# A change to a kernel

A Trainium2 kernel in Tile. Each change is traced through the code before it is run; then its result is given, and at the end why.

## The inputs

From the reference program:

~~~python
D_MODEL = 1024
BATCH = 1
SEQ = 512
DEPTH = 2
N_HEADS = 16
HEAD_DIM = D_MODEL // N_HEADS
D_FF = -(-8 * D_MODEL // (3 * 256)) * 256
N_A_LAYERS = DEPTH // 2
N_B_LAYERS = DEPTH - N_A_LAYERS
BLOCK = 128
ROPE_THETA = 10000.0
NORM_EPS = 1e-6
DILATED_BRANCHES = ((128, 1), (512, 4), (2048, 16))
DEPTH_2 = 1
HG_HEADS = 4
HG_KDIM = 128
HG_VDIM = 128
HG_KWIDTH = HG_HEADS * HG_KDIM
HG_WIDTH = HG_HEADS * HG_VDIM
DA_HEADS = 4
DA_HEAD_DIM = 64
DA_WIDTH = DA_HEADS * 2 * DA_HEAD_DIM
MIX_WIDTH = HG_WIDTH + DA_WIDTH
IN_SIZES = (HG_KWIDTH, HG_KWIDTH, HG_WIDTH, HG_WIDTH, DA_WIDTH, DA_WIDTH, DA_WIDTH)
IN_WIDTH = sum(IN_SIZES)
D_FF_2 = -(-8 * D_MODEL // (3 * 256)) * 256
CHUNK = 64
Q_BLOCK = 128
EPS = 1e-6
N_MOD = 6
_drawn_inputs = setup_inputs
def setup_inputs(seed=0):
    out = dict(first_inputs(seed))
    for name, value in second_inputs(seed + 1).items():
        if name != "x":
            out[name + "_2"] = value
    return out
def setup_inputs(seed=0):
    import zlib
    import numpy as np
    out = dict(_drawn_inputs(seed))
    spreads = {}
    factors = {'norm_mix': 3.272,
     'norm_kv': 8.0,
     'norm_ffn': 2.922,
     'norm_final': 2.708,
     'b_ada_2': 4.443,
     'norm1_w_2': 7.539,
     'hgrn_gnorm_w_2': 8.0,
     'diff_lambda_k1_2': 4.634,
     'diff_lambda_q2_2': 64.0,
     'diff_lambda_k2_2': 64.0,
     'diff_subln_w_2': 64.0,
     'norm2_w_2': 8.0,
     'final_norm_w_2': 7.678}
    for name, (base, spread) in spreads.items():
        noise = np.random.default_rng([zlib.crc32(name.encode()), seed]).standard_normal(out[name].shape)
        drawn = base * np.exp(spread * noise) if base else spread * noise
        out[name] = __import__('jax').numpy.asarray(drawn.astype(out[name].dtype))
    for name, factor in factors.items():
        out[name] = (out[name] * factor).astype(out[name].dtype)
    return out
~~~

## The kernel

This version passes the check below. Parts that the changes do not touch are left out, as marked.

~~~python
import math
from contextlib import ExitStack
import numpy as np
import concourse.bass as bass
import concourse.tile as tile
from concourse import mybir
from concourse._compat import with_exitstack
FT = mybir.dt.float32
FR = mybir.dt.float32r
U8 = mybir.dt.uint8
I32 = mybir.dt.int32
AF = mybir.ActivationFunctionType
OP = mybir.AluOpType
P = 128
T = 512
D = 1024
KT = 8
NTB = 4
FF = 2816
NF = FF // P
HALF = NF // 2
EPS = 1e-6
NEG = -1.0e30
UNIT = 16
LATE = 2
ORDER2 = (0, 1, 2, 3, 4, 5, 6, 7)
LAT = 0.2
RAWBUFS = 2
QKBUFS = 2
VEC = {}
# ... lines 31 to 36 left out
NVEC = _o
CST = {"tri": 0, "nones": 1, "mask0": 2, "ident": 3}
def weight_plan():
    tiles = []
    gains = {}
    def gain(name, width, i0):
        for hu in range(i0 // 8, len(tiles) // 8):
            gains[hu] = (name, width)
    def form_a(name, m_list, nk=KT, k0=0, c0=0):
        for m in m_list:
            for k in range(nk):
                tiles.append((name, (k0 + k) * P, c0 + m * P))
    def form_b(name, c0):
        for k in range(KT):
            for j in range(4):
                tiles.append((name, k * P, c0 + j * P))
    def pair_k(name, ca, cb):
        for k in range(KT):
            for c in (ca, cb):
                tiles.append((name, k * P, c))
    def out_proj(name, order):
        for ks in (order[:KT - LATE], order[KT - LATE:]):
            for m in range(KT):
                for k in ks:
                    tiles.append((name, k * P, m * P))
    def ffn(g, u, d):
        for half in range(2):
            for f in range(half * HALF, (half + 1) * HALF):
                form_a(g, [f])
                form_a(u, [f])
            form_a(d, range(8), nk=HALF, k0=half * HALF)
# ... lines 68 to 103 left out
PLAN, GAINS = weight_plan()
NTILES = len(PLAN)
NUNITS = -(-NTILES // UNIT)
class Core:
    def __init__(self, nc):
        self.nc = nc
        self.pe_t = 0.0
        self.act_t = 0.0
        self.dve_t = 0.0
        self.flags = {}
        self.free = list(range(8))
        self.held = []
        self.threads = []
    def mm(self, out, lhsT, rhs, start, stop, n=512, group=True):
        self.nc.tensor.matmul(out, lhsT, rhs, start=start, stop=stop, skip_group_check=not group)
        self.pe_t += n / 2400.0 * (4 if rhs.dtype == FT else 1) + 0.003
    def tr(self, out, in_, ident):
        self.nc.tensor.transpose(out, in_, ident)
        self.pe_t += 0.11
    def act(self, out, in_, func, n=512, **kw):
        self.nc.scalar.activation(out, in_, func, **kw)
        extra = sum(0.09 for k in ("scale", "bias", "accum_out") if k in kw and not isinstance(kw[k], float))
        self.act_t = max(self.act_t, self.pe_t) + n / 1200.0 + 0.06 + extra
        return self.act_t + LAT
    def _dve(self, n, rate):
        self.dve_t = max(self.dve_t, self.pe_t) + n / rate + 0.07
        return self.dve_t + LAT
    def tt(self, out, a, b, op, n=512):
        self.nc.vector.tensor_tensor(out, a, b, op)
        return self._dve(n, 960.0)
    def ts(self, out, a, s1, s2, op0, op1=None, n=512, fast=True):
        if op1 is None:
            self.nc.vector.tensor_scalar(out, a, s1, None, op0)
        else:
            self.nc.vector.tensor_scalar(out, a, s1, s2, op0, op1)
        return self._dve(n, 1920.0 if fast else 960.0)
    def stt(self, out, a, s, b, op0, op1, n=512):
        self.nc.vector.scalar_tensor_tensor(out, a, s, b, op0, op1)
        return self._dve(n, 960.0)
    def now(self):
        return self.pe_t + LAT
    def set(self, flag, t=0.0):
        self.flags[flag] = t
    def get(self, *flags):
        for f in flags:
            if f not in self.flags:
                yield f
        t = max(self.flags[f] for f in flags)
        if t > self.pe_t:
            yield t
    def alloc(self, n=1):
        if len(self.free) < n:
            yield lambda: len(self.free) >= n
        got, self.free = self.free[:n], self.free[n:]
        return got
    def reserve(self, banks):
        self.held = [b for b in banks if b not in self.free]
        self.free = [b for b in self.free if b not in banks]
    def release(self, banks):
        self.free += [b for b in banks if b not in self.held]
        self.held = [b for b in self.held if b not in banks]
    def spawn(self, gen, prio=10):
        th = [prio, len(self.threads), gen, None, 0.0]
        self.threads.append(th)
    def run(self, main):
        self.spawn(main, 1000)
        live = self.threads
        while live:
            ready = []
            for th in live:
                c = th[3]
                if c is None or (c in self.flags if isinstance(c, str) else c()):
                    ready.append(th)
            assert ready, ([(th[0], th[3]) for th in live], self.free)
            now = [th for th in ready if th[4] <= self.pe_t]
            if now:
                th = min(now, key=lambda q: (q[0], q[1]))
            else:
                th = min(ready, key=lambda q: q[4])
                self.pe_t = th[4]
# ... lines 184 to 189 left out
            if isinstance(r, (int, float)):
                th[4] = r
            else:
                th[3] = r
@with_exitstack
def kernel_body(ctx: ExitStack, tc, wst, wada, xT, vec, cst, rope, bias1, alibi, hmask, out):
    nc = tc.nc
    E = Core(nc)
    ctx.enter_context(tc.manual_schedule())
    persist = ctx.enter_context(tc.tile_pool(name="persist", bufs=1))
    wpool = ctx.enter_context(tc.tile_pool(name="wpool", bufs=3))
    tmp = ctx.enter_context(tc.tile_pool(name="tmp", bufs=2))
    psum = ctx.enter_context(tc.tile_pool(name="psum", bufs=1, space=bass.MemoryType.PSUM))
    ps = psum.tile([P, 8, 512], FT, name="ps")
    h = persist.tile([P, KT, T], FT, name="h")
    xh = persist.tile([P, KT, T], FR, name="xh")
    xl = persist.tile([P, KT, T], FR, name="xl")
    vt = persist.tile([P, NVEC], FT, name="vt")
    ident = persist.tile([P, P], FT, name="ident")
    cr = persist.tile([P, 4, P], FR, name="cr")
    ones = persist.tile([P, 1], FT, name="ones")
    mod = persist.tile([P, 48], FT, name="mod")
    sc = persist.tile([P, KT], FT, name="sc")
    acc = persist.tile([P, T], FT, name="acc")
    acc2 = persist.tile([P, T], FT, name="acc2")
    rb = persist.tile([P, T], FT, name="rb")
    rc = persist.tile([P, 4, NTB], FT, name="rc")
    gv = persist.tile([P, 64], FT, name="gv")
    def V(name, k=0, n=1):
        o, _ = VEC[name]
        return vt[:, o + k:o + k + n]
    def C(name):
        return cr[:, CST[name], :]
    raw, half_hi, half_lo = {}, {}, {}
    state = {"loaded": 0, "prepped": 0, "i": 0}
    NHALF = -(-NTILES // 8)
    def load_unit(split=1):
        u = state["loaded"]
        t = wpool.tile([P, UNIT * P], FT, name="wraw", bufs=RAWBUFS)
        n = min(UNIT, NTILES - u * UNIT) * P
        s = n // split
        for i in range(split):
            nc.sync.dma_start(t[:, i * s:(i + 1) * s], wst[u, :, i * s:(i + 1) * s])
        raw[u] = t
        state["loaded"] += 1
    def prep_half(split=1):
# ... lines 236 to 240 left out
        hi = wpool.tile([P, 1024], FR, name="whi")
        lo = wpool.tile([P, 1024], FR, name="wlo")
        g = GAINS.get(hu)
        if g is None:
            s = n // split
            for i in range(split):
                c = slice(i * s, (i + 1) * s)
                E.act(hi[:, c], src[:, c], AF.Copy, n=s)
                E.tt(lo[:, c], src[:, c], hi[:, c].bitcast(FT), OP.subtract, n=s)
        else:
            name, w = g
            for i in range(n // w):
                k = PLAN[t0 + i * (w // P)][1] // P
                c = slice(i * w, (i + 1) * w)
                E.act(hi[:, c], src[:, c], AF.Copy, scale=V(name, k), n=w)
                E.stt(lo[:, c], src[:, c], V(name, k), hi[:, c].bitcast(FT), OP.mult, OP.subtract, n=w)
        half_hi[hu], half_lo[hu] = hi, lo
        state["prepped"] += 1
    def wtile(i, n=1, look=2):
        hu = i // 8
        while state["prepped"] <= min(hu + look, NHALF - 1):
            while state["loaded"] <= min(state["prepped"] // 2 + RAWBUFS - 1, NUNITS - 1):
                load_unit()
            prep_half()
        o = (i % 8) * P
        return half_hi[hu][:, o:o + n * P], half_lo[hu][:, o:o + n * P]
    def take(n):
        i = state["i"]
        state["i"] += n
        return i
    def skip_to_unit():
        state["i"] = -(-state["i"] // UNIT) * UNIT
    def xs(k):
        return xh[:, k, :], xl[:, k, :]
    def mm3(o, w, x, first, last):
        E.mm(o, w[0], x[0], first, False)
        E.mm(o, w[0], x[1], False, False)
        E.mm(o, w[1], x[0], False, last)
    def gemm_a(bank, i0, x=xs, nk=KT, stride=1, look=2, hook=None, need=None):
        for k in range(nk):
            if need:
                yield from E.get(f"{need}{k}")
            mm3(ps[:, bank, :], wtile(i0 + k * stride, look=look), x(k), k == 0, k == nk - 1)
            if hook:
                hook(k)
            yield
    def gemm_b(banks, i0, hook=None, need=None):
        for k in range(KT):
            if hook:
                hook(k)
            if need:
                yield from E.get(f"{need}{k}")
            wh, wl = wtile(i0 + 4 * k, 4)
            for tb in range(NTB):
                o = ps[:, banks[tb], :]
                a, b = xh[:, k, tb * P:(tb + 1) * P], xl[:, k, tb * P:(tb + 1) * P]
                E.mm(o, a, wh, k == 0, False)
                E.mm(o, a, wl, False, False)
                E.mm(o, b, wh, False, k == KT - 1)
                yield
    def split_hi(k, gain=None):
        if gain is None:
            return E.act(xh[:, k, :], h[:, k, :], AF.Copy)
        return E.act(xh[:, k, :], h[:, k, :], AF.Copy, scale=V(gain, k))
    def split_lo(k, gain=None):
        if gain is None:
            return E.tt(xl[:, k, :], h[:, k, :], xh[:, k, :].bitcast(FT), OP.subtract)
        return E.stt(xl[:, k, :], h[:, k, :], V(gain, k), xh[:, k, :].bitcast(FT), OP.mult, OP.subtract)
    def square(a, k, gain=None):
        q = tmp.tile([P, T], FT, name="sq") if k else a
        if gain is None:
            return q, E.act(q, h[:, k, :], AF.Square)
        return q, E.act(q, h[:, k, :], AF.Square, scale=V(gain, k))
    def update(m, bank, tag, x=True, gain=None, scale=None, gain2=None, after=None):
        if scale is None:
            d = E.tt(h[:, m, :], ps[:, bank, :], h[:, m, :], OP.add)
        else:
            d = E.stt(h[:, m, :], ps[:, bank, :], scale(m), h[:, m, :], OP.mult, OP.add)
        E.release([bank])
        if tag is None:
            return
        yield d
        if x and after is None:
            d1 = split_hi(m, gain)
            yield d1
# ... lines 326 to 338 left out
        E.set(f"{tag}a{m}", d)
        if x and after is not None:
            yield from E.get(f"{after}{m}")
            d1 = split_hi(m, gain)
# ... lines 343 to 345 left out
    def col_sums(src, bank):
        for tb in range(NTB):
            E.mm(ps[:, bank, tb:tb + 1], src[:, tb * P:(tb + 1) * P], ones, True, True, n=16)
    def rsqrt_cols(dst, m):
        t = tmp.tile([P, 3, NTB], FT, name="rs")
        yield E.act(t[:, 0], m, AF.Ln, n=4)
        yield E.act(t[:, 1], t[:, 0], AF.Exp, scale=-0.5, n=4)
        E.tt(t[:, 2], t[:, 1], t[:, 1], OP.mult, n=4)
        E.tt(t[:, 2], t[:, 2], m, OP.mult, n=4)
        E.ts(t[:, 2], t[:, 2], -0.5, 1.5, OP.mult, OP.add, n=4)
        yield E.tt(dst, t[:, 1], t[:, 2], OP.mult, n=4)
    def rstd_cols(dst, src, bank, width):
        col_sums(src, bank)
        yield E.now()
        m = tmp.tile([P, NTB], FT, name="ms")
        yield E.ts(m, ps[:, bank, 0:NTB], 1.0 / width, EPS, OP.mult, OP.add, n=4)
        yield from rsqrt_cols(dst, m)
    def bcast(src, bank):
        for tb in range(NTB):
            E.tr(ps[:, bank, tb * P:(tb + 1) * P], src[:, tb:tb + 1].to_broadcast([P, P]), ident)
    def norm(tag, cols, banks=None, table=None, gate=None):
        yield from E.get(f"{tag}a{KT - 1}")
        if gate:
            yield from E.get(gate)
        b = banks or (yield from E.alloc())
        preload()
        yield from rstd_cols(rc[:, 0], acc, b[0], D)
# ... lines 373 to 376 left out
        yield E.now()
        E.set(f"{tag}rb", E.act(rb, ps[:, b[0], :], AF.Copy))
        if banks is None:
            E.release(b)
    LNEXP = "natural_log_exp_and_others"
    SILU = "silu_and_others"
    table = {"now": None}
    def preload(name=LNEXP):
        nc.scalar.preload_act_table_set(name)
        E.act_t += 1.3
    KEYS = (((1, 0), (3, 384)), ((2, 0),), ((0, 0),))
    QRYS = (((2, 0), (0, 384)), ((1, 0),), ((3, 0),))
    GW = (512, 256, 512)
    KPOS = {j: (g, c0) for g, bl in enumerate(KEYS) for j, c0 in bl}
    ZB = (0, 2, 4)
    PASSES = ((0, 0), (0, 1), (1, 0))
    def out_proj(tag, o, flags, xfree, upd, order=tuple(range(KT)), scale=None):
        def add_k(k):
            yield from E.get(flags[k])
            yield E.act(xh[:, k, :], o[:, k, :], AF.Copy)
            E.set(f"{tag}k{k}", E.tt(xl[:, k, :], o[:, k, :], xh[:, k, :].bitcast(FT), OP.subtract))
        def partial(m, b):
            yield E.now()
            if scale is None:
                E.tt(h[:, m, :], ps[:, b, :], h[:, m, :], OP.add)
            else:
                E.stt(h[:, m, :], ps[:, b, :], scale(m), h[:, m, :], OP.mult, OP.add)
            E.release([b])
        yield from E.get(xfree)
        for k in range(KT):
            E.spawn(add_k(k), 5)
        early, late = order[:KT - LATE], order[KT - LATE:]
        i = take(KT * KT)
        for m in range(KT):
            b = yield from E.alloc()
            for y, k in enumerate(early):
                yield from E.get(f"{tag}k{k}")
                mm3(ps[:, b[0], :], wtile(i + m * len(early) + y), xs(k), y == 0, k == early[-1])
                yield
            E.spawn(partial(m, b[0]), 3)
        i += KT * len(early)
        for m0 in range(0, KT, 4):
            banks = []
            for y, k in enumerate(late):
                yield from E.get(f"{tag}k{k}")
                for m in range(m0, m0 + 4):
                    if y == 0:
                        banks += yield from E.alloc()
                    mm3(ps[:, banks[m - m0], :], wtile(i + m * LATE + y), xs(k), y == 0, k == late[-1])
                    if k == late[-1]:
                        E.spawn(upd(m, banks[m - m0]), 3)
                    yield
            if m0:
                for k in range(KT):
                    E.set(f"{tag}r{k}", E.now())
    def ffn(tag, pool, explicit, upd, scale=None):
        ph = [pool.tile([P, T], FR, name=f"ph{i}") for i in range(HALF)]
        pl = [pool.tile([P, T], FR, name=f"pl{i}") for i in range(HALF)]
        def act_chain(half, f, bg, bu):
            if half:
                yield from E.get(f"{tag}d{f}")
            s = pool.tile([P, T], FT, name="fs", bufs=2)
            if explicit:
                yield E.act(s, ps[:, bg, :], AF.Silu)
                d = E.tt(s, ps[:, bu, :], s, OP.mult)
            else:
                yield from E.get(f"{tag}rb")
                g = pool.tile([P, T], FT, name="fg", bufs=2)
                u = pool.tile([P, T], FT, name="fu", bufs=2)
                d = E.tt(g, ps[:, bg, :], rb, OP.mult)
                E.tt(u, ps[:, bu, :], rb, OP.mult)
                yield d
                yield E.act(s, g, AF.Silu)
                d = E.tt(s, s, u, OP.mult)
            E.release([bg, bu])
            yield d
            yield E.act(ph[f], s, AF.Copy)
            E.set(f"{tag}p{half}_{f}", E.tt(pl[f], s, ph[f].bitcast(FT), OP.subtract))
        for half in range(2):
            for f in range(HALF):
                bg, bu = yield from E.alloc(2)
                first = half == 0 and f == 0
                yield from gemm_a(bg, take(KT), need=f"{tag}x" if first else None)
                yield from gemm_a(bu, take(KT))
                E.spawn(act_chain(half, f, bg, bu), 4)
            for m in range(KT):
                b = yield from E.alloc()
                hook = (lambda k: E.set(f"{tag}d{k}", E.now())) if m == KT - 1 else None
                yield from gemm_a(b[0], take(HALF), lambda k: (ph[k], pl[k]), nk=HALF,
                                  need=f"{tag}p{half}_" if m == 0 else None, hook=hook)
                E.spawn(upd(m, b[0], half), 3)
    nc.sync.dma_start(h[:, 0, :], xT[:, 0, :])
    load_unit(split=4)
    nc.sync.dma_start(vt, vec)
    nc.sync.dma_start(h[:, 1, :], xT[:, 1, :])
    craw = tmp.tile([P, 4, P], FT, name="craw", tag="sq")
    nc.sync.dma_start(craw, cst)
    nc.sync.dma_start(h[:, 2, :], xT[:, 2, :])
    load_unit()
    for k in range(3, KT):
        nc.sync.dma_start(h[:, k, :], xT[:, k, :])
    nc.vector.memset(ones, 1.0)
    preload()
    def make_vz(pool):
        vz = [pool.tile([P, NTB, 2, P], FR, name=f"vz{i}") for i in range(2)]
        for t in vz:
            nc.gpsimd.memset(t.bitcast(FT), 0.0)
        return vz
    def evac_v(tag, pool, p, bank, vz, keep=False):
        yield from E.get(f"{tag}0rb")
        f = pool.tile([P, T], FT, name="vT", bufs=2)
        d = E.tt(f, ps[:, bank, :], rb, OP.mult)
        E.release([] if keep else [bank])
        if keep:
            E.set("Az1_-1", d)
        yield d
        if p:
            yield from E.get(f"{tag}pv{p - 1}")
        b = yield from E.alloc()
        for j in range(NTB):
            E.tr(ps[:, b[0], j * P:(j + 1) * P], f[:, j * P:(j + 1) * P], ident)
        yield E.now()
        z = ps[:, b[0], :].rearrange("p (j hd e) -> p j hd e", j=NTB, hd=2)
        hi = [vz[0][:, :, hd, hd * 64:(hd + 1) * 64] for hd in range(2)]
        for hd in range(2):
            d = E.act(hi[hd], z[:, :, hd, :], AF.Copy, n=256)
        yield d
        for hd in range(2):
            d = E.tt(vz[1][:, :, hd, hd * 64:(hd + 1) * 64], z[:, :, hd, :], hi[hd].bitcast(FT), OP.subtract, n=256)
        E.release(b)
        E.set(f"{tag}v{p}", d)
    def gemm_two(banks, i0, hook=None, need=None):
        for k in range(KT):
            if hook:
                hook(k)
            if need:
                yield from E.get(f"{need}{k}")
            for y in range(2):
                mm3(ps[:, banks[y], :], wtile(i0 + 2 * k + y), xs(k), k == 0, k == KT - 1)
            yield
    def pv(tag, p, w, vz, o):
        b = yield from E.alloc()
        first = True
        for j in (1, 3, 2, 0):
            g, c0 = KPOS[j]
            yield from E.get(f"{tag}w{g}_{p}", f"{tag}v{p}")
            n = T - P * j
            for x, y in PASSES:
                for hd in range(2):
                    E.mm(ps[:, b[0], j * P:], vz[x][:, j, hd, :], w[g][y][:, hd, c0:c0 + n], first, True, n=n,
                         group=False)
                    first = False
        E.set(f"{tag}pv{p}", E.now())
        yield E.now()
        E.set(f"{tag}o{p}", E.act(o[:, p, :], ps[:, b[0], :], AF.Copy))
        E.release(b)
    def attention0(pool):
        o = pool.tile([P, KT, T], FT, name="o")
        vz = make_vz(pool)
        qk = {}
        def evac_qk(p, which, bank, scale, keep=False):
            yield from E.get("A0rb")
            f = pool.tile([P, T], FT, name="qkf", bufs=2)
            d = E.stt(f, ps[:, bank, :], scale, rb, OP.mult, OP.mult)
            E.release([] if keep else [bank])
            if keep:
                E.set("Az2_-1", d)
            yield d
            if p >= QKBUFS:
                yield from E.get(f"Aqk{p - QKBUFS}")
            hi = pool.tile([P, T], FR, name=which + "hi", bufs=QKBUFS)
            lo = pool.tile([P, T], FR, name=which + "lo", bufs=QKBUFS)
            qk[which, p] = (hi, lo)
            yield E.act(hi, f, AF.Copy)
            E.set(f"A{which}{p}", E.tt(lo, f, hi.bitcast(FT), OP.subtract))
        def first_hook(k):
            if k == 0:
                for kk in range(2):
                    split_hi(kk, "norm_mix0")
                    E.set(f"A0x{kk}", split_lo(kk, "norm_mix0"))
                nc.scalar.activation(cr, craw, AF.Copy)
                nc.vector.tensor_copy(ident, craw[:, 3, :])
            if k + 2 < KT:
                split_hi(k + 2, "norm_mix0")
                E.set(f"A0x{k + 2}", split_lo(k + 2, "norm_mix0"))
            q, d = square(acc, k)
            if k:
                d = E.tt(acc, acc, q, OP.add)
            E.set(f"A0a{k}", d)
        def pair(p):
# ... lines 567 to 569 left out
            def chain(g):
# ... lines 571 to 573 left out
                t = e[g] = pool.tile([P, 2, GW[g]], FT, name=f"e{g}")
# ... lines 575 to 580 left out
                hi = pool.tile([P, 2, GW[g]], FR, name=f"sph{g}")
                lo = pool.tile([P, 2, GW[g]], FR, name=f"spl{g}")
                sp[g] = (hi, lo)
                yield E.act(hi, t, AF.Copy, n=n)
                E.set(f"As{g}_{p}", E.tt(lo, t, hi.bitcast(FT), OP.subtract, n=n))
            def weights(g):
# ... lines 587 to 590 left out
                if last:
                    E.release((ZB[g], ZB[g] + 1))
                yield d
                if p:
                    yield from E.get(f"Apv{p - 1}")
                hi = pool.tile([P, 2, GW[g]], FR, name=("wh0", "wh1", "sph2")[g])
                lo = pool.tile([P, 2, GW[g]], FR, name=("wl0", "wl1", "spl2")[g])
                w[g] = (hi, lo)
                yield E.act(hi, e[g], AF.Copy, n=n)
                d = E.tt(lo, e[g], hi.bitcast(FT), OP.subtract, n=n)
                E.set(f"Ae{g}_{p}")
                E.set(f"Aw{g}_{p}", d)
            def suffix(j):
                g, c0 = KPOS[j]
                for hd in range(2):
                    for j2 in range(3, j - 1, -1):
                        g2, c2 = KPOS[j2]
                        n = T - P * j2
                        for i in range(2):
                            E.mm(ps[:, ZB[g] + hd, c0 + P * (j2 - j):c0 + T - P * j],
                                 C("tri") if j2 == j else C("nones"), sp[g2][i][:, hd, c2:c2 + n],
                                 False, True, n=n, group=False)
            yield from E.get(f"Aq{p}", f"Ak{p}")
            q, kk = qk["q", p], qk["k", p]
            for g, blocks in enumerate(KEYS):
                yield from E.get(f"Az{g}_{p - 1}")
                for a, b in PASSES:
                    for j, c0 in blocks:
                        for hd in range(2):
                            r = slice(hd * 64, hd * 64 + 64)
                            E.mm(ps[:, ZB[g] + hd, c0:c0 + T - P * j], kk[a][r, j * P:(j + 1) * P],
                                 q[b][r, j * P:], (a, b) == (0, 0) and c0 == 0, False, n=T - P * j, group=False)
                for j, c0 in blocks:
                    for hd in range(2):
                        E.mm(ps[:, ZB[g] + hd, c0:c0 + P], C("ident"), C("mask0"), False, True, n=P, group=False)
                E.spawn(chain(g), 10)
            E.set(f"Aqk{p}", E.now())
            yield from E.get(f"As0_{p}")
            suffix(3)
            yield from E.get(f"As1_{p}")
            suffix(1)
            E.spawn(weights(0), 10)
            suffix(2)
            E.spawn(weights(1), 10)
            yield from E.get(f"As2_{p}")
            suffix(0)
            for g in range(2):
                E.set(f"Asp{g}_{p}", E.now())
            E.spawn(weights(2), 10)
            yield from pv("A", p, w, vz, o)
            E.set(f"Asp2_{p}", E.now())
        state["i"] = 0
        prep_half(split=2)
        E.reserve(range(6))
        E.set("Az0_-1")
        E.spawn(norm("A0", "Arc", (4,)), 5)
        for p in range(8):
            if p == 0:
                b = yield from E.alloc(2)
                yield from gemm_two(b, take(2 * KT), hook=first_hook, need="A0x")
                E.spawn(evac_qk(p, "q", b[0], 0.125), 4)
                E.spawn(evac_qk(p, "k", b[1], 1.0), 4)
                E.spawn(pair(p), 10 + p)
            for which, scale in (("q", 0.125), ("k", 1.0))[:2 * (p > 0)]:
                if p >= QKBUFS:
                    yield from E.get(f"Aqk{p - QKBUFS}")
                early = (p, which) == (1, "q")
                b = (5,) if early else (yield from E.alloc())
                yield from gemm_a(b[0], take(KT))
                E.spawn(evac_qk(p, which, b[0], scale, early), 4)
                if which == "k":
                    E.spawn(pair(p), 10 + p)
            if p >= 2:
                yield from E.get(f"Av{p - 2}")
            b = (yield from E.alloc()) if p else (3,)
            yield from gemm_a(b[0], take(KT))
            E.spawn(evac_v("A", pool, p, b[0], vz, not p), 4)
        E.set("Ax", E.now())
        yield from out_proj("O0", o, [f"Ao{k}" for k in range(KT)], "Ax",
                            lambda m, b: update(m, b, "F0", gain="norm_ffn0", after="O0r"))
    def ada(pool):
        tiles = []
        def load():
            i = len(tiles)
            if i < 6 * KT:
                wt = pool.tile([P, D], FT, name="adaw", bufs=4)
                nc.sync.dma_start(wt, wada[i // KT, i % KT])
                tiles.append(wt)
        yield from E.get("F0rb")
        for _ in range(3):
            load()
        yield E.pe_t + 15.0
        yield E.act(sc, V("c", 0, KT), AF.Silu, n=8)
        for j in range(6):
            a = pool.tile([P, D], FT, name="adacc", bufs=2)
            for k in range(KT):
                i = j * KT + k
                if k == 0:
                    d = E.ts(a, tiles[i], sc[:, k:k + 1], None, OP.mult, n=D)
                else:
                    d = E.stt(a, tiles[i], sc[:, k:k + 1], a, OP.mult, OP.add, n=D)
                load()
                yield max(E.pe_t + 4.0, d)
            b = yield from E.alloc()
            for m in range(KT):
                E.mm(ps[:, b[0], m:m + 1], a[:, m * P:(m + 1) * P], ones, True, True, n=16)
            yield E.now()
            E.tt(mod[:, j * 8:j * 8 + 8], ps[:, b[0], 0:8], V("b_ada", j * 8, 8), OP.add, n=8)
            E.release(b)
        E.set("mod", E.now())
    X0 = (0, 4, 6)
    def softmax_rows(s, g, banks, bias, mx, den):
        d = 0.0
        c = X0[g]
        for i, c0 in QRYS[g]:
            n = P * (i + 1)
            for hd in range(2):
                nc.vector.tensor_tensor_reduce(s[:, hd, c0:c0 + n], ps[:, banks[hd], c0:c0 + n], bias[:, T - n:],
                                               1.0, 2 * NEG, OP.add, OP.max, mx[:, c:c + 1])
                d = E._dve(n + 20, 960.0)
                c += 1
        cs = slice(X0[g], c)
        yield E.ts(mx[:, cs], mx[:, cs], -1.0, None, OP.mult, n=4)
        c = X0[g]
        for i, c0 in QRYS[g]:
            n = P * (i + 1)
            for hd in range(2):
# ... lines 718 to 723 left out
    def attention1(pool):
        o = pool.tile([P, KT, T], FT, name="o")
        vz = make_vz(pool)
        bias = pool.tile([P, T], FT, name="bias")
        rp = pool.tile([P, 2, T], FT, name="rp")
        nc.sync.dma_start(bias, bias1)
        nc.sync.dma_start(rp, rope)
        qk = {}
        def evac_qk(p, which, bank, scale, x):
            yield from E.get("Brope")
            if x >= 2:
                yield from E.get(f"Bf{x - 2}")
            f = pool.tile([P, T], FT, name="rf", bufs=2)
            fs = pool.tile([P, T], FT, name="rfs", bufs=2)
            t1 = pool.tile([P, T], FT, name="rt", bufs=2)
            d = E.act(f, ps[:, bank, :], AF.Copy)
            for q4 in range(4):
                s4 = q4 ^ 1
                nc.sync.dma_start(fs[q4 * 32:(q4 + 1) * 32, :], f[s4 * 32:(s4 + 1) * 32, :])
            E.stt(t1, ps[:, bank, :], scale, rp[:, 0, :], OP.mult, OP.mult)
            E.release([bank])
            yield d + 2.4
            yield E.stt(fs, fs, scale, rp[:, 1, :], OP.mult, OP.mult)
            yield E.tt(t1, t1, fs, OP.add)
            if p >= 2:
                yield from E.get(f"Bqk{p - 2}")
            hi = pool.tile([P, T], FR, name=which + "hi", bufs=2)
            lo = pool.tile([P, T], FR, name=which + "lo", bufs=2)
            qk[which, p] = (hi, lo)
            yield E.act(hi, t1, AF.Copy)
            d = E.tt(lo, t1, hi.bitcast(FT), OP.subtract)
            E.set(f"Bf{x}")
            E.set(f"B{which}{p}", d)
        def rope_scale():
            yield from E.get("B0rb")
            for i in range(2):
                d = E.tt(rp[:, i, :], rp[:, i, :], rb, OP.mult)
            E.set("Brope", d)
        def pair(p):
            last = p == 7
            mx = pool.tile([P, 8], FT, name="mx", bufs=2)
            den = pool.tile([P, 8], FT, name="den", bufs=2)
            s, w = [None] * 3, [None] * 3
            def rows(g):
                s[g] = pool.tile([P, 2, GW[g]], FT, name=f"s{g}")
                yield from softmax_rows(s[g], g, (ZB[g], ZB[g] + 1), bias, mx, den)
                c = X0[g]
                for i, c0 in QRYS[g]:
                    n = P * (i + 1)
                    for hd in range(2):
                        a = s[g][:, hd, c0:c0 + n]
                        if g == 2:
                            d = E.act(a, a, AF.Copy, scale=den[:, c:c + 1], n=n)
                        else:
                            d = E.ts(a, a, den[:, c:c + 1], None, OP.mult, n=n)
                        c += 1
                E.set(f"Bs{g}_{p}", d)
            def weights(g):
                n = 2 * GW[g]
                yield E.now()
                z = ps[:, ZB[g]:ZB[g] + 2, 0:GW[g]]
                if p:
                    yield from E.get(f"Bpv{p - 1}")
                hi = pool.tile([P, 2, GW[g]], FR, name=f"wh{g}")
                lo = pool.tile([P, 2, GW[g]], FR, name=f"wl{g}")
                w[g] = (hi, lo)
                yield E.act(hi, z, AF.Copy, n=n)
                d = E.tt(lo, z, hi.bitcast(FT), OP.subtract, n=n)
                E.set(f"Bz{g}_{p}", d)
                E.set(f"Bw{g}_{p}", d)
                if last:
                    E.release((ZB[g], ZB[g] + 1))
            yield from E.get(f"Bq{p}", f"Bk{p}")
            q, kk = qk["q", p], qk["k", p]
            for g, blocks in enumerate(QRYS):
                if p:
                    yield from E.get(f"Bz{g}_{p - 1}")
                for a, b in PASSES:
                    for i, c0 in blocks:
                        n = P * (i + 1)
                        for hd in range(2):
                            r = slice(hd * 64, hd * 64 + 64)
                            E.mm(ps[:, ZB[g] + hd, c0:c0 + n], q[b][r, i * P:(i + 1) * P], kk[a][r, 0:n],
                                 (a, b) == (0, 0) and c0 == 0, (a, b) == (1, 0), n=n, group=False)
                E.spawn(rows(g), 10)
            E.set(f"Bqk{p}", E.now())
            for g in range(3):
                yield from E.get(f"Bs{g}_{p}")
                for i, ci in QRYS[g]:
                    for j in range(i + 1):
                        gj, cj = KPOS[j]
                        for hd in range(2):
                            cc = cj + P * (i - j)
                            E.tr(ps[:, ZB[gj] + hd, cc:cc + P], s[g][:, hd, ci + P * j:ci + P * (j + 1)], ident)
            for g in range(3):
                E.spawn(weights(g), 10)
            yield from pv("B", p, w, vz, o)
# ... lines 821 to 853 left out
    def explicit_x(bank, gain, shift, tag):
        ts = []
        for k in range(KT):
            t = tmp.tile([P, T], FT, name="ut", tag="sq")
            d = E.tt(t, ps[:, bank, :], h[:, k, :], OP.mult)
            yield d
            d = E.act(t, t, AF.Identity, scale=gain(k), bias=shift(k))
            d = E.act(xh[:, k, :], t, AF.Copy)
            yield d
            E.set(f"{tag}x{k}", E.tt(xl[:, k, :], t, xh[:, k, :].bitcast(FT), OP.subtract))
    def mod_col(j):
        return lambda k: mod[:, j * 8 + k:j * 8 + k + 1]
    ga, gb = gv[:, 0:8], gv[:, 8:16]
    def modulation():
        yield from E.get("mod")
        for g, j, names in ((ga, 8, ("norm1", "norm_final")), (gb, 32, ("norm2",))):
            E.ts(g, mod[:, j:j + 8], 1.0, None, OP.add, n=8)
            for n in names:
                d = E.tt(g, g, V(n, 0, 8), OP.mult, n=8)
        E.set("mods", d)
    def norm_in():
# ... lines 875 to 879 left out
        m = tmp.tile([P, NTB], FT, name="ms")
# ... lines 881 to 896 left out
    def norm_mid(tag, gain, shift):
        yield from E.get(f"{tag}a{KT - 1}")
        b = yield from E.alloc(2)
        preload()
        yield from rstd_cols(rc[:, 0], acc, b[0], D)
        bcast(rc[:, 0], b[1])
        yield E.now()
        yield from explicit_x(b[1], gain, shift, tag)
        preload(SILU)
        E.release(b)
    def head_norm(pool, bank, width, gain, dst):
        yield E.now()
        q = pool.tile([P, T], FT, name="hsq", bufs=2)
        d = E.act(q, ps[:, bank, :], AF.Square)
        yield d
        E.act(dst, ps[:, bank, :], AF.Copy)
        c = tmp.tile([P, NTB], FT, name="hc")
        yield from rstd_cols(c, q, bank, width)
        bcast(c, bank)
        yield E.now()
        yield E.stt(dst, dst, gain, ps[:, bank, :], OP.mult, OP.mult)
    def layer2(pool):
        o = pool.tile([P, KT, T], FT, name="o")
        vh = pool.tile([P, NTB, 512], FT, name="vh")
        va = pool.tile([P, NTB, 512], FT, name="va")
        hm = pool.tile([P, 7, P], U8, name="hm")
        hmf = pool.tile([P, 7, P], FT, name="hmf", tag="at", bufs=2)
# ... lines 924 to 926 left out
        def setup():
            t = gv[:, 32:48]
            l0, l1 = V("lb", 0, 4), V("lb", 4, 4)
            nc.vector.tensor_copy(hm, hmf)
            E.tt(t[:, 0:4], l0, l1, OP.max, n=4)
            E.tt(t[:, 4:8], l0, t[:, 0:4], OP.subtract, n=4)
            E.tt(t[:, 8:12], l1, t[:, 0:4], OP.subtract, n=4)
            lp = pool.tile([P, 2, 64], FT, name="lp")
            for i in range(2):
                nc.vector.tensor_tensor_reduce(lp[:, i, :], V("lam", 128 * i, 64), V("lam", 128 * i + 64, 64), 1.0,
                                               0.0, OP.mult, OP.add, t[:, 12 + i:13 + i])
                d = E._dve(64, 960.0)
            yield d
            yield E.act(t[:, 4:14], t[:, 4:14], AF.Exp, n=10)
            E.tt(t[:, 0:4], t[:, 4:8], t[:, 8:12], OP.add, n=4)
            nc.vector.reciprocal(t[:, 0:4], t[:, 0:4])
            E.tt(lb, t[:, 4:8], t[:, 0:4], OP.mult, n=4)
            E.ts(om, lb, -1.0, 1.0, OP.mult, OP.add, n=4)
            E.tt(nlam, t[:, 13:14], t[:, 12:13], OP.subtract, n=1)
            E.ts(nlam, nlam, -0.2, None, OP.add, n=1)
            E.set("Csetup", E.ts(sub, V("subln"), 0.8, None, OP.mult, n=1))
        def evac_f(hd, bank):
            yield from E.get("Csetup")
            if hd >= 2:
                yield from E.get(f"Chgo{hd - 2}")
            f = pool.tile([P, T], FT, name="hf", bufs=2)
            k = pool.tile([P, T], FT, name="hk", bufs=2)
            fq[hd] = [f, k]
            yield E.act(f, ps[:, bank, :], AF.Sigmoid)
            E.release([bank])
            yield E.ts(f, f, om[:, hd:hd + 1], lb[:, hd:hd + 1], OP.mult, OP.add)
            E.set(f"Cf{hd}", E.ts(k, f, -1.0, 1.0, OP.mult, OP.add))
        def evac_q(hd, bank):
            if hd >= 2:
                yield from E.get(f"Chgo{hd - 2}")
            q = pool.tile([P, T], FT, name="hq", bufs=2)
            fq["q", hd] = q
            E.set(f"Chq{hd}", E.act(q, ps[:, bank, :], AF.Copy))
            E.release([bank])
        def evac_a(hd, which, bank):
            if hd >= 1:
                yield from E.get(f"Cqk{hd - 1}")
            hi = pool.tile([P, T], FR, name=which + "hi")
            lo = pool.tile([P, T], FR, name=which + "lo")
            qk[which, hd] = (hi, lo)
            scale = 0.125 if which == "q" else 1.0
            yield E.act(hi, ps[:, bank, :], AF.Copy, scale=scale)
            d = E.stt(lo, ps[:, bank, :], scale, hi.bitcast(FT), OP.mult, OP.subtract)
            E.release([bank])
            E.set(f"C{which}{hd}", d)
        def evac_g(hd, bank):
            yield from E.get(f"Chgo{hd}")
            sg = pool.tile([P, T], FT, name="sg", tag="hf", bufs=2)
            yield E.act(sg, ps[:, bank, :], AF.Silu)
            E.release([bank])
            E.set(f"Co{hd}", E.tt(o[:, hd, :], o[:, hd, :], sg, OP.mult))
        def vcols(dst, flag):
            b = yield from E.alloc(4)
            yield from gemm_b(b, take(32))
            def evac():
                yield E.now()
                for tb in range(NTB):
                    d = E.act(dst[:, tb, :], ps[:, b[tb], :], AF.Copy)
                    E.release([b[tb]])
                E.set(flag, d)
            E.spawn(evac(), 4)
        def one(evac, *args, need=None):
            b = yield from E.alloc()
            yield from gemm_a(b[0], take(KT), need=need)
            E.spawn(evac(*args, b[0]), 4)
        def hgrn(heads):
            for hd in heads:
# ... lines 999 to 1001 left out
                at = pool.tile([P, 10, P], FT, name="at", bufs=2)
                a4 = at[:, 0:4, :]
                def blocks(b):
                    for t4 in range(4):
                        c = slice(t4 * P, (t4 + 1) * P)
                        E.mm(ps[:, b, c], k[:, c], q[:, c], True, True, n=P)
# ... lines 1008 to 1012 left out
                E.tt(a4, p4, ident[:, None, :].to_broadcast([P, 4, P]), OP.mult)
                E.release(b)
                size = T
                for lv in range(9):
                    hh = 1 << lv
                    yield d
                    b = yield from E.alloc()
                    if lv < 7:
                        blocks(b[0])
                    elif lv == 7:
                        E.mm(ps[:, b[0], 0:P], k[:, 0:P], q[:, P:2 * P], True, True, n=P)
                        E.mm(ps[:, b[0], P:2 * P], k[:, 2 * P:3 * P], q[:, 3 * P:], True, True, n=P)
                    else:
                        for s in range(2):
                            E.mm(ps[:, b[0], s * 256:(s + 1) * 256], k[:, s * P:(s + 1) * P], q[:, 256:], True, True,
                                 n=256)
                    yield E.now()
# ... lines 1030 to 1044 left out
                    elif lv == 7:
                        E.act(at[:, 4:6, :], p4[:, 0:2, :], AF.Copy, n=256)
                    else:
                        d = E.act(at[:, 6:10, :], p4, AF.Copy)
                    E.release(b)
                yield from E.get("Cvh")
                yield d
                b = yield from E.alloc()
                steps = [(s, at[:, s, :], s, 1) for s in range(4)]
                steps += [(0, at[:, 4, :], 1, 1), (2, at[:, 5, :], 3, 1)]
                steps += [(0, at[:, 6:8, :], 2, 2), (1, at[:, 8:10, :], 2, 2)]
                for x, (s, r, t0, nt) in enumerate(steps):
                    E.mm(ps[:, b[0], t0 * P:(t0 + nt) * P], vh[:, s, hd * P:(hd + 1) * P], r, x == 0, True,
                         n=nt * P, group=False)
                yield from head_norm(pool, b[0], P, V("gnorm"), o[:, hd, :])
                E.release(b)
                E.set(f"Chgo{hd}", E.dve_t)
        AB = (0, 2, 0)
        TB = (0, 2, 1)
        def attn():
            for hd in range(4):
                yield from E.get("Cva")
                al = pool.tile([P, T], FT, name="al")
                nc.sync.dma_start(al, alibi[hd])
                avh = pool.tile([P, NTB, P], FR, name="avh")
                avl = pool.tile([P, NTB, P], FR, name="avl")
                src = va[:, :, hd * P:(hd + 1) * P]
                yield E.act(avh, src, AF.Copy)
                dv = E.tt(avl, src, avh.bitcast(FT), OP.subtract)
                yield from E.get(f"Cq{hd}", f"Ck{hd}")
                q, kk = qk["q", hd], qk["k", hd]
                mx = pool.tile([P, 8], FT, name="mx")
                den = pool.tile([P, 8], FT, name="den")
                s, w = [None] * 3, [None] * 3
                def rows(g):
                    s[g] = pool.tile([P, 2, GW[g]], FT, name=f"s{g}")
# ... lines 1081 to 1093 left out
                def weights(g):
                    n = GW[g]
                    yield E.now()
                    z = ps[:, TB[g], 0:n]
                    hi = pool.tile([P, n], FR, name=f"wh{g}")
                    lo = pool.tile([P, n], FR, name=f"wl{g}")
                    w[g] = (hi, lo)
                    yield E.act(hi, z, AF.Copy, n=n)
                    E.set(f"Cw{g}_{hd}", E.tt(lo, z, hi.bitcast(FT), OP.subtract, n=n))
                for g, blocks in enumerate(QRYS):
                    if g == 2:
                        yield E.dve_t
                    for a, b in PASSES:
                        for i, c0 in blocks:
                            n = P * (i + 1)
                            for m in range(2):
                                r = slice(m * 64, m * 64 + 64)
                                E.mm(ps[:, AB[g] + m, c0:c0 + n], q[b][r, i * P:(i + 1) * P], kk[a][r, 0:n],
                                     (a, b) == (0, 0) and c0 == 0, (a, b) == (1, 0), n=n, group=False)
                    E.spawn(rows(g), 10)
                    yield E.now()
                E.set(f"Cqk{hd}", E.now())
                for g in range(3):
                    yield from E.get(f"Cs{g}_{hd}")
                    for i, ci in QRYS[g]:
                        for j in range(i + 1):
                            gj, cj = KPOS[j]
                            cc = cj + P * (i - j)
                            E.tr(ps[:, TB[gj], cc:cc + P], s[g][:, 0, ci + P * j:ci + P * (j + 1)], ident)
                for g in range(3):
                    E.spawn(weights(g), 10)
                first = True
                for j in (1, 3, 2, 0):
                    g, c0 = KPOS[j]
                    yield from E.get(f"Cw{g}_{hd}")
                    n = T - P * j
                    for x, y in PASSES:
                        E.mm(ps[:, 3, j * P:], (avh, avl)[x][:, j, :], w[g][y][:, c0:c0 + n], first, True, n=n,
                             group=False)
                        first = False
                yield from head_norm(pool, 3, P, sub, o[:, 4 + hd, :])
                E.set(f"Co{4 + hd}", E.dve_t)
            E.release(range(4))
        E.spawn(setup(), 8)
        E.spawn(hgrn((0, 2)), 10)
        E.spawn(hgrn((1, 3)), 11)
        for hd in range(2):
            yield from one(evac_f, hd, need="L2x" if hd == 0 else None)
            yield from one(evac_q, hd)
        yield from vcols(vh, "Cvh")
        yield from vcols(va, "Cva")
        for hd in range(2, 4):
            yield from one(evac_f, hd)
            yield from one(evac_q, hd)
        yield lambda: all(b in E.free for b in range(4))
        E.reserve(range(4))
        E.spawn(attn(), 9)
        for hd in range(4):
            for which in ("q", "k"):
                yield from one(evac_a, hd, which)
        for hd in range(4):
            yield from one(evac_g, hd)
        E.set("Cx", E.now())
        yield from E.get("L2h")
        yield from out_proj("O2", o, [f"Co{k}" for k in range(KT)], "Cx",
                            lambda m, b: update(m, b, "F2", x=False, scale=mod_col(2)), ORDER2, mod_col(2))
    def final():
        yield from E.get(f"Za{KT - 1}")
        b = yield from E.alloc(2)
        preload()
        yield from rstd_cols(rc[:, 0], acc, b[0], D)
        bcast(rc[:, 0], b[1])
        yield E.now()
        for k in range(KT):
            E.stt(h[:, k, :], h[:, k, :], V("final", k), ps[:, b[1], :], OP.mult, OP.mult)
            nc.sync.dma_start(out[:, k, :], h[:, k, :])
    def down(nxt, **kw):
        def upd(m, b, half):
            return update(m, b, nxt if half else None, scale=kw.get("scale"), x=kw.get("x", True),
                          gain2=kw.get("gain2"))
        return upd
    def main():
        with tc.tile_pool(name="attn0", bufs=1) as pool:
            yield from attention0(pool)
        with tc.tile_pool(name="ffn0", bufs=1) as pool:
# ... lines 1179 to 1184 left out
        with tc.tile_pool(name="attn1", bufs=1) as pool:
            yield from attention1(pool)
        with tc.tile_pool(name="ffn1", bufs=1) as pool:
            E.spawn(norm("F1", "F1rc", table=SILU), 2)
            yield from ffn("F1", pool, False, down("L2", x=False, gain2="norm_final"))
        with tc.tile_pool(name="layer2", bufs=1) as pool:
            E.spawn(norm_in(), 2)
            yield from layer2(pool)
        with tc.tile_pool(name="ffn2", bufs=1) as pool:
            E.spawn(norm_mid("F2", lambda k: gb[:, k:k + 1], mod_col(3)), 2)
            yield from ffn("F2", pool, True, down("Z", x=False, scale=mod_col(5)))
        yield from final()
    E.run(main())
def _cols(a):
    return np.ascontiguousarray(a.reshape(-1, P).T)
def _constants():
    f = np.float32
    s = np.arange(P)
    cst = np.stack([
        np.where(s[:, None] >= s[None, :], -1.0, 0.0),
        -np.ones((P, P)),
        np.where(s[:, None] >= s[None, :], NEG, 0.0),
        np.eye(P),
# ... lines 1208 to 1249 left out
_ORDER = ("wst", "wada", "xT", "vec", "cst", "rope", "bias1", "alibi", "hmask")
def kernel(**inputs):
# ... lines 1252 to 1255 left out
    args = [nc.dram_tensor(n, arrays[n].shape, mybir.dt.from_np(arrays[n].dtype), kind="ExternalInput").ap()
            for n in _ORDER]
    out = nc.dram_tensor("out", (P, KT, T), FT, kind="ExternalOutput").ap()
# ... lines 1259 to 1264 left out
~~~

## The check

Each version is built for the chip and then run in the instruction-level simulator with its race detector on. The run must end, and the outputs must be finite and agree with the reference within bounds. A version can fail by a data race, a semaphore race, a deadlock, NaN or inf, wrong values, a read of memory that it has not written, or a refusal by the build. The simulator fills memory that was never written with NaN and refuses most reads of bytes that still belong to an earlier tile. Tile gives a tile its slot at its first write; tiles of one tag take their slots in the order in which the code first writes them, while other ready work may be reordered; a deadlock over slots is found when the kernel is built.

## Change 1, to the kernel above

~~~diff
--- before.py
+++ after.py
@@ -284,6 +284,15 @@
             if hook:
                 hook(k)
             yield
+    def gemm_two(banks, i0, hook=None, need=None, sk=1, sm=KT):
+        for k in range(KT):
+            if hook:
+                hook(k)
+            if need:
+                yield from E.get(f"{need}{k}")
+            for y in range(2):
+                mm3(ps[:, banks[y], :], wtile(i0 + sk * k + sm * y), xs(k), k == 0, k == KT - 1)
+            yield
     def gemm_b(banks, i0, hook=None, need=None):
         for k in range(KT):
             if hook:
@@ -455,9 +464,11 @@
         for half in range(2):
             for f in range(HALF):
                 bg, bu = yield from E.alloc(2)
-                first = half == 0 and f == 0
-                yield from gemm_a(bg, take(KT), need=f"{tag}x" if first else None)
-                yield from gemm_a(bu, take(KT))
+                if half == 0 and f == 0:
+                    yield from gemm_two((bg, bu), take(2 * KT), need=f"{tag}x")
+                else:
+                    yield from gemm_a(bg, take(KT))
+                    yield from gemm_a(bu, take(KT))
                 E.spawn(act_chain(half, f, bg, bu), 4)
             for m in range(KT):
                 b = yield from E.alloc()
@@ -505,15 +516,6 @@
             d = E.tt(vz[1][:, :, hd, hd * 64:(hd + 1) * 64], z[:, :, hd, :], hi[hd].bitcast(FT), OP.subtract, n=256)
         E.release(b)
         E.set(f"{tag}v{p}", d)
-    def gemm_two(banks, i0, hook=None, need=None):
-        for k in range(KT):
-            if hook:
-                hook(k)
-            if need:
-                yield from E.get(f"{need}{k}")
-            for y in range(2):
-                mm3(ps[:, banks[y], :], wtile(i0 + 2 * k + y), xs(k), k == 0, k == KT - 1)
-            yield
     def pv(tag, p, w, vz, o):
         b = yield from E.alloc()
         first = True
@@ -647,7 +649,7 @@
         for p in range(8):
             if p == 0:
                 b = yield from E.alloc(2)
-                yield from gemm_two(b, take(2 * KT), hook=first_hook, need="A0x")
+                yield from gemm_two(b, take(2 * KT), hook=first_hook, need="A0x", sk=2, sm=1)
                 E.spawn(evac_qk(p, "q", b[0], 0.125), 4)
                 E.spawn(evac_qk(p, "k", b[1], 1.0), 4)
                 E.spawn(pair(p), 10 + p)
@@ -691,9 +693,19 @@
                     d = E.stt(a, tiles[i], sc[:, k:k + 1], a, OP.mult, OP.add, n=D)
                 load()
                 yield max(E.pe_t + 4.0, d)
+            b = yield from E.alloc(2)
+            for y in range(2):
+                E.mm(ps[0:1, b[y], :], ones, a[:, y * 512:(y + 1) * 512], True, True)
+            yield E.now()
+            row = pool.tile([1, D], FT, name="adar", bufs=2)
+            for y in range(2):
+                d = E.act(row[:, y * 512:(y + 1) * 512], ps[0:1, b[y], :], AF.Copy)
+                E.release([b[y]])
+            r8 = pool.tile([KT, P], FT, name="ada8", bufs=2)
+            nc.sync.dma_start(r8, row)
+            yield d + 3.0
             b = yield from E.alloc()
-            for m in range(KT):
-                E.mm(ps[:, b[0], m:m + 1], a[:, m * P:(m + 1) * P], ones, True, True, n=16)
+            E.tr(ps[:, b[0], 0:KT], r8, ident[0:KT, 0:KT])
             yield E.now()
             E.tt(mod[:, j * 8:j * 8 + 8], ps[:, b[0], 0:8], V("b_ada", j * 8, 8), OP.add, n=8)
             E.release(b)
@@ -1137,9 +1149,12 @@
         E.spawn(setup(), 8)
         E.spawn(hgrn((0, 2)), 10)
         E.spawn(hgrn((1, 3)), 11)
-        for hd in range(2):
-            yield from one(evac_f, hd, need="L2x" if hd == 0 else None)
-            yield from one(evac_q, hd)
+        b = yield from E.alloc(2)
+        yield from gemm_two(b, take(2 * KT), need="L2x")
+        E.spawn(evac_f(0, b[0]), 4)
+        E.spawn(evac_q(0, b[1]), 4)
+        yield from one(evac_f, 1)
+        yield from one(evac_q, 1)
         yield from vcols(vh, "Cvh")
         yield from vcols(va, "Cva")
         for hd in range(2, 4):
~~~

### Trace

1. The diff, hunk by hunk.
 - `gemm_two` moves up to sit beside `gemm_a` and gains `sk=1, sm=KT`. It reads `wtile(i0 + sk * k + sm * y)`, so it touches tags `whi`, `wlo`, `wraw` and two PSUM banks.
 - `ffn`: the first gate/up pair of each call runs in one `gemm_two((bg, bu), take(2 * KT), need=f"{tag}x")`.
 - The old `gemm_two` is removed.
 - `attention0` passes `sk=2, sm=1`.
 - `ada`: eight N=1 matmuls become two [1,512] matmuls into two banks, a copy to `adar` [1,1024], a DMA to `ada8` [8,128] and one transpose into 8 columns.
 - `layer2`: the first f/q pair uses `gemm_two(b, take(2 * KT), need="L2x")`.

2. Do the indices match the stored weights? `ffn` in `weight_plan` appends `form_a(g, [f])`, eight tiles over k, and then `form_a(u, [f])`. Gate tile k is i0+k and up tile k is i0+8+k, which `sk=1, sm=8` gives: k=0 reads 0 and 8, k=3 reads 3 and 11, k=7 reads 7 and 15. In `layer2` the old code took 8 for f and then 8 for q, so the same formula keeps both. In `attention0`, 2k+y is unchanged. Indices close.

3. Are start/stop flags and banks sound? Each bank gets `first` at k=0 and `last` at k=7, and bg and bu are different banks. Interleaving two groups in different banks cannot clear the other's written-bits, since the Trainium skill's PSUM page gives a zero region of one bank. Closed.

4. How many weight halves are live under the new order? `wtile` does `hu = i // 8` and then `while state["prepped"] <= min(hu + look, NHALF - 1): ... prep_half()`, with `look=2`. Each `prep_half` creates `hi = wpool.tile([P, 1024], FR, name="whi")` and `lo` likewise, and `wpool` has `bufs=3`. The printed `take` counts before the F0 ffn are 8, 16 and 64, so i0 is a multiple of 8. Call its half H.
 - k=0, y=0: hu=H, so halves up to H+2 are prepared. H, H+1 and H+2 fill three slots.
 - k=0, y=1: hu=H+1, so H+3 is prepared. This is a fourth tile of tags `whi` and `wlo`, and it needs the slot of H.
 - k=1, y=0: `half_hi[H]` is read again, at column 128.
 - k=4, y=0: column 512 of H is read.
 - k=7, y=0: column 896 of H is read; this is its last use.
 So H+3's first write comes in the code before seven more reads of H.

5. Did the old order have this? `gemm_a(bg)` finished all of H before `gemm_a(bu)` asked for H+1, so H+3 was first written after H's last read. `attention0`'s pair uses tiles 0..15 in rising order (2k+y). In `out_proj` the late loop reads `i + m * LATE + y` with four m, which is eight tiles inside one half. Every printed older walk finishes a half before entering the next. The new walk alternates between two.

6. Can the fourth tile simply wait? Tile gives H+3 the slot only when H is released, and the release depends on every accessor of H, including gate matmul k=7. The kernel sets `tc.manual_schedule()`, and `Core.run` decides the order of instructions. The ACT write of `hi` and the DVE write of `lo` for H+3 are therefore emitted at k=0, y=1, ahead of later work on their engines. The question is whether gate matmul k=7 needs something queued behind those writes.

7. Follow F0. Main waits by `E.get("F0x0")`, then F0x1, and so on. `update` runs with `after="O0r"`: after that flag it calls `split_hi`, yields, and then finishes the x part (the lines around 343 are left out, but `split_lo` is the only printed producer of `xl` on this path). The eight ACT splits advance `act_t` by about 0.49 each, so the last `split_lo` becomes due several microseconds after the first. Main resumes once x0 is due and emits the H+3 `lo` write on DVE, while `split_lo(7)` is still to be emitted. Gate matmul k=7 needs `xl[:, 7, :]`. The cycle is: the DVE write of `wlo` H+3 waits for H's release, H's release waits for PE at k=7, PE at k=7 waits for `split_lo(7)`, and that sits behind the `wlo` write on DVE. The Trainium skill's TensorE page calls the VectorE and ScalarE queues strict FIFO, so the later split cannot pass on the chip.

8. Do the other uses lean on F0's timing? F2 is plainer. `explicit_x` emits `E.act(t, t, AF.Identity...)`, the `xh` copy and the `xl` subtract one k at a time with yields between. At x0 the ACT and DVE work for x1..x7 is not yet emitted, so the H+3 writes stand before it on both engines. L2 has the same `gemm_two` with `need="L2x"`; `norm_in` is partly left out. A scheduler that moved x work ahead of the blocked writes would avoid the cycle; `manual_schedule` in the code speaks against that.

9. Could it become a stale read instead? The slot is handed over only after release, and release depends on all accessors, so H's bytes are not overwritten early. The symptom is waiting.

10. `ada` operands. `ones` [128,1] as stationary and `a` [128,512] as moving give an output of [1,512] fp32, exactly one bank. ACT copies PSUM partition 0 to `row`, each half before the DMA. `r8` [8,128] takes 1024 elements from `row` [1,1024]; element counts agree, so r8[m,p] = row[m*128+p]. Whether the builder accepts differing shapes is not printed. The transpose of [8,128] with `ident[0:KT, 0:KT]` gives [128,8], matching `mod` column m. `ident` is written in `first_hook`, long before. `alloc(2)` holds no bank while asking. New space is 2*4096 + 2*512 bytes, about 9 KiB.

11. `layer2` spawn order: `evac_f(0, b[0])` waits `Csetup`, and `evac_q(0, b[1])` waits nothing; each releases its bank. No wait is lost there.

12. Weighing: indices, PSUM groups and the `ada` route hold apart from the DMA shape. The firm fault is four weight halves in three slots, with the oldest still to be read. It is met first in F0's opening pair and again in L2 and F2. The forecast is a deadlock over slots, found at build time.

Verdict before the run: it deadlocks (chance of passing: 14 in 100).

### Result

The version deadlocked.

~~~text
DeadlockException: Deadlock detected!
Tile wraw_2560 (needed by I-2561, InstDMACopy from kernel.py::232) is waiting for a slot of tag 'wraw' (without tag= or offset=, a tile's tag is its name) of pool 'wpool' (bufs=2); all of that tag's slots are held by wraw_2362, wraw_2473.
Tile whi_2482 (needed by I-2484, InstActivation from kernel.py::124) is waiting for a slot of tag 'whi' (without tag= or offset=, a tile's tag is its name) of pool 'wpool' (bufs=3); all of that tag's slots are held by whi_2364, whi_2398, whi_2475.
If the tiles on a line above must be live at the same time, raise bufs= for their tag or give some of them another tag.
  line 1274, in kernel: with tile.TileContext(nc) as tc:
~~~

## Trying a fix

Steps 4 and 6 found this. `whi_2482` is the fourth half, and `whi_2364`, `whi_2398` and `whi_2475` fill `bufs=3`; I-2484 is the blocked ACT write. `wraw_2560`, for the load I-2561, waits behind `wraw_2362` and `wraw_2473`. The alternating `gemm_two` needs `look=1`.

~~~diff
--- before.py
+++ after.py
@@ -285,5 +285,5 @@
                 hook(k)
             yield
-    def gemm_two(banks, i0, hook=None, need=None, sk=1, sm=KT):
+    def gemm_two(banks, i0, hook=None, need=None, sk=1, sm=KT, look=1):
         for k in range(KT):
             if hook:
@@ -292,5 +292,5 @@
                 yield from E.get(f"{need}{k}")
             for y in range(2):
-                mm3(ps[:, banks[y], :], wtile(i0 + sk * k + sm * y), xs(k), k == 0, k == KT - 1)
+                mm3(ps[:, banks[y], :], wtile(i0 + sk * k + sm * y, look=look), xs(k), k == 0, k == KT - 1)
             yield
     def gemm_b(banks, i0, hook=None, need=None):
@@ -650,5 +650,5 @@
             if p == 0:
                 b = yield from E.alloc(2)
-                yield from gemm_two(b, take(2 * KT), hook=first_hook, need="A0x", sk=2, sm=1)
+                yield from gemm_two(b, take(2 * KT), hook=first_hook, need="A0x", sk=2, sm=1, look=2)
                 E.spawn(evac_qk(p, "q", b[0], 0.125), 4)
                 E.spawn(evac_qk(p, "k", b[1], 1.0), 4)
~~~

With `look=1` the pair prepares only H, H+1 and H+2, which fit three slots. H+3 is first written by the next `gemm_a`, after all reads of H. All three alternating calls get this, and `attention0` keeps `look=2`. No space is added. The remaining risk is the new `ada` route, whose reshaping DMA and one-row matmul have not yet run, and the closeness of values to the bounds. The build already traced those lines, which favours a pass. Chance of passing: 85 in 100.

The patched version passed the check.

The run confirms that the build no longer deadlocks and that values agree; the patched version was not run on a chip. The patch cures the fault and keeps the interleaving, giving up some preparation ahead: H+3 waits for the next `gemm_a`. "All three alternating calls" is false: two call lines serve F0, F1, F2 and L2, four uses. No other printed walk alternates between halves. The `ada` hunk was not tested alone.

## Why change 1 failed

Full slots alone would only make a write wait. The wait cannot end when work that the remaining reads of H need is emitted behind that write, as steps 7 and 8 argue, in F0 partly on left-out lines. The order comes from `tc.manual_schedule()` and `Core.run`.

On a chip. The build stops while the instructions are being ordered, so no program exists and nothing reaches a chip.

The trace in hindsight. Step 4 decided it, and its count of slots holds. Step 7 is false in one number: "advance `act_t` by about 0.49 each" omits the pointer scale; with `gain="norm_ffn0"` it is 512/1200 + 0.06 + 0.09, about 0.58. Its cycle through `split_lo(7)` on DVE also rests partly on left-out lines of `update`; the message names the ACT write and no such pair. Step 8 is false in one detail: `explicit_x` has no yield between setting x0 and the DVE product `E.tt(t, ps[:, bank, :], h[:, k, :], OP.mult)` for k=1, so that one instruction is emitted before main resumes; the ACT work for x1 and all work for x2 to x7 still comes later. That the stop lies in F0 is likely, not named. Step 10's doubt over the [1,1024] to [8,128] DMA is settled: the patched version keeps it unchanged and passes. With `look=1` the pairs in L2 and F2, and in F1, which steps 8 and 12 do not list, pass too; whether any of them would deadlock alone with `look=2` was not run.

To carry over. When a loop is interleaved over two runs of prefetched tiles, count the tiles alive at once, the lookahead from the further run plus the nearer run still to be read, against that tag's `bufs`. Where the count is larger, check that nothing the remaining reads need is emitted behind the write that waits for a slot.
